# A change to a kernel

A Trainium2 kernel in raw Bass. Each change is traced through the code before it is run; then its result is given, and at the end why.

## The inputs

From the reference program:

~~~python
D_MODEL = 2048
BATCH = 1
SEQ = 256
DEPTH = 1
SGU_WIDTH = D_MODEL // 2
SGU_CHUNK = 128
SGU_GROUPS = 8
SGU_GROUP_DIM = SGU_WIDTH // SGU_GROUPS
HY_WIDTH = D_MODEL // 2
HY_ORDER = 2
HY_SHORT = 3
HY_EMB = 33
HY_BANDS = (HY_EMB - 1) // 2
HY_FILTER_HIDDEN = 64
HY_DIRS = 2
HY_DECAY_TARGET = 1e-2
HY_FAST_DECAY = 0.3
HY_SLOW_DECAY = 1.5
HY_FILTER_INIT_SCALE = 0.05
N_BRANCHES = 2
D_FF = 4 * D_MODEL
IN_WIDTH = 2 * SGU_WIDTH + (HY_ORDER + 1) * HY_WIDTH + N_BRANCHES * D_MODEL
N_MOD = 6
DEEPNORM_ALPHA = (2.0 * DEPTH) ** 0.25
DEEPNORM_BETA = (8.0 * DEPTH) ** -0.25
LN_EPS = 1e-5
DEPTH_2 = 2
N_MIXERS = 4
WIDTH = D_MODEL
EPS = 1e-6
CONV_WIDTH = 31
HG_HEAD_DIM = 128
HG_HEADS = WIDTH // HG_HEAD_DIM
HG_CHUNK = 64
DA_HEAD_DIM = 128
DA_HEADS = WIDTH // (2 * DA_HEAD_DIM)
DA_V_DIM = 2 * DA_HEAD_DIM
ROPE_THETA = 500000.0
ROPE_DIM = DA_HEAD_DIM // 4
Q_BLOCK = 128
FN_GROUPS = 8
FN_GROUP_DIM = WIDTH // FN_GROUPS
N_CONV = len(range(0, DEPTH_2, N_MIXERS))
def setup_inputs(seed=0):
    out = dict(first_inputs(seed))
    for name, value in second_inputs(seed + 1).items():
        if name != "x":
            out[name + "_2"] = value
    return out
def setup_inputs(seed=0):
    import zlib
    import numpy as np
    out = dict(_drawn_inputs(seed))
    spreads = {}
    factors = {'b_ada': 5.045,
     'b_in': 8.0,
     'sgu_ln_g': 8.0,
     'sgu_ln_b': 41.454,
     'sgu_b': 8.0,
     'hy_conv_b': 8.0,
     'hy_w1': 5.436,
     'hy_b1': 8.0,
     'hy_w2': 4.649,
     'hy_b2': 8.0,
     'hy_freq': 8.0,
     'hy_w3': 4.556,
     'b_o': 5.813,
     'b_m1': 8.0,
     'b_m2': 5.63,
     'conv_norm_2': 3.957,
     'conv_dw_b_2': 2.985,
     'conv_ln_g_2': 5.181,
     'conv_ln_b_2': 5.761,
     'hgrn_o_norm_2': 46.968,
     'hgrn_norm_2': 3.548,
     'hgrn_lb_fwd_2': 3.014,
     'hgrn_lb_bwd_2': 3.115}
    for name, (base, spread) in spreads.items():
        noise = np.random.default_rng([zlib.crc32(name.encode()), seed]).standard_normal(out[name].shape)
        drawn = base * np.exp(spread * noise) if base else spread * noise
        out[name] = __import__('jax').numpy.asarray(drawn.astype(out[name].dtype))
    for name, factor in factors.items():
        out[name] = (out[name] * factor).astype(out[name].dtype)
    return out
~~~

## The kernel

This version passes the check below. Parts that the changes do not touch are left out, as marked.

~~~python
import math
from collections import deque
from contextlib import ExitStack
import numpy as np
import concourse.bass as bass
from concourse import mybir
F32 = mybir.dt.float32
F32R = mybir.dt.float32r
U8 = mybir.dt.uint8
ACT = mybir.ActivationFunctionType
ALU = mybir.AluOpType
P = 128
T = 256
D = 2048
ALPHA = 2.0 ** 0.25
RING = 4
NSPLIT = 4
NTRIPLE = 9
NEARLY = 3
ZH, ZU, ZV, ZG = 16, 0, 8, 40
def columns():
    at, off = {}, 0
    for name, n in (("c", 16), ("b_ada", 96), ("b_in", 72), ("sgu_ln_g", 8), ("sgu_ln_b", 8),
                    ("hy_conv_w", 72), ("hy_conv_b", 24), ("hy_skip", 16), ("b_o", 16),
                    ("ln1_g", 16), ("ln1_b", 16), ("b_m1", 64), ("b_m2", 16), ("ln2_g", 16), ("ln2_b", 16),
                    ("conv_norm_2", 16), ("conv_dw_2", 31 * 16), ("conv_dw_b_2", 16), ("conv_ln_g_2", 16),
                    ("conv_ln_b_2", 16), ("hgrn_norm_2", 16), ("hgrn_lb_fwd_2", 32), ("hgrn_lb_bwd_2", 32),
                    ("hgrn_o_norm_2", 1)):
        at[name] = (off, n)
        off += n
    return at, off
COLS, NCOLS = columns()
def shape_constants():
    f = np.float32
    L = T
# ... lines 36 to 60 left out
class Program:
    def __init__(self, nc, sem):
        self.nc = nc
        self.sem = sem
        self.queue = {e: [] for e in ("PE", "ACT", "DVE", "POOL", "SP")}
        self.now = {}
        self.count = {}
        self.phase("p0")
    def phase(self, name):
        for e in ("PE", "ACT", "DVE", "POOL"):
            self.now[e] = self.sem(f"{name}_{e}")
            self.count[self.now[e].name] = 0
    def op(self, engine, fn, *waits, signal=True):
        token = None
        if signal:
            s = self.now[engine]
            self.count[s.name] += 1
            token = (s, self.count[s.name])
        self.queue[engine].append((flat(waits), fn, token and (token[0], 1)))
        return token
    def dma(self, engine, sem, out, in_, *waits):
        self.count[sem.name] = self.count.get(sem.name, 0) + 16
        token = (sem, self.count[sem.name])
        self.queue[engine].append((flat(waits), lambda e: e.dma_start(out, in_), (sem, 16)))
        return token
    def emit(self, engine, eng):
        known = {}
        for waits, fn, inc in self.queue[engine]:
            for s, v in waits:
                if known.get(s.name, 0) < v:
                    eng.wait_ge(s, v)
                    known[s.name] = v
            if fn is None:
                continue
            ins = fn(eng)
            if inc:
                ins.then_inc(*inc)
def flat(waits):
    out = []
    for w in waits:
        if w is None:
            continue
        if isinstance(w, list):
            out += flat(w)
        else:
            out.append(w)
    return out
def build(nc, d, out):
    ctx = ExitStack()
    with ctx:
        _build(nc, ctx, d, out)
def _build(nc, ctx, d, out):
    def sb(name, shape, dt=F32):
        return ctx.enter_context(nc.sbuf_tensor(name, shape, dt))
    def sem(name):
        return ctx.enter_context(nc.semaphore(name))
# ... lines 117 to 121 left out
    with nc.sbuf_tensor("Ah", [P, 16, T], F32R) as Ah, nc.sbuf_tensor("Al", [P, 16, T], F32R) as Al:
        pass
    AF = sb("AF", [P, 2, 4096])
    with nc.sbuf_tensor("Bh", [P, 32, T], F32R) as Bh, nc.sbuf_tensor("Bl", [P, 32, T], F32R) as Bl:
        pass
    BF = sb("BF", [P, 64, T])
    XR = sb("XR", [P, 16, T])
    vec = sb("vec", [P, NCOLS])
    mod = sb("mod", [P, 96])
    ident = sb("ident", [P, P])
    ones = sb("ones", [P, 3, P])
    masks = sb("masks", [P, 8, P], U8)
    tmpA = [sb(f"tmpA{i}", [P, T]) for i in range(4)]
    misc = sb("misc", [P, 5760])
    ps = [ctx.enter_context(nc.psum_tensor(f"ps{i}", [P, 512], F32)) for i in range(8)]
    def col(name, i=0):
        o = COLS[name][0] + i
        return vec[:, o:o + 1]
    s_const = sem("s_const")
    s_scr = [sem(f"s_scr{i}") for i in range(2)]
    maskf = misc[:, 2048:3072].rearrange("p (a b) -> p a b", a=8)
    for dst, name in ((vec, "vec"), (ident, "k_ident")):
        k_tok = dma("SP", s_const, dst[:], d[name])
    for j, n in enumerate((1.0, 1.0 / 1024, 1.0 / 2048)):
        t_ones = op("DVE", lambda e, j=j, n=n: e.memset(ones[:, j, :], n))
    KC = [k_tok, t_ones]
    order = []
    def stream(name, n, parts=(0, 1)):
        for part in parts:
            order.append((name, n, part))
# ... lines 152 to 184 left out
    def load():
        while ring_free and st["dma"] < len(order):
            j = st["dma"]
            name, n, part = order[j]
            i, freed = ring_free.popleft()
            slot_of[j] = i
            arrived[j] = dma("SP", s_ring[i], ring[i][:], d[name][n][:, 8 * part:8 * part + 8, :], freed)
            st["dma"] += 1
    def split_upto(i):
        while st["split"] <= min(i, len(order) - 1):
# ... lines 195 to 200 left out
            freed = half_free.get(h - NSPLIT)
            t1 = op("ACT", lambda e, hi=hi, src=src: e.copy(hi[:], src), arrived[h], freed)
            t2 = op("DVE", lambda e, hi=hi, lo=lo, src=src: e.tensor_tensor(lo[:], src, hi[:].bitcast(F32), ALU.subtract),
                    arrived[h], t1, freed)
# ... lines 205 to 211 left out
    def run_later(part):
        if part == 0:
            todo = list(later)
            del later[:]
            for f in todo:
                f()
            for g in tasks:
                next(g, None)
        for g in list(ticks):
            if next(g, 0) == 0:
                ticks.remove(g)
    def flush():
        while later:
            todo = list(later)
            del later[:]
            for f in todo:
                f()
    def mm_block(dst, kind, rhs, first, last, *waits, halves_of=(0, 1), hold=None):
        tok = None
        for part in halves_of:
# ... lines 232 to 237 left out
            def tile(k, h=h, part=part, hi=hi, lo=lo, last_half=last_half):
                xh, xl, xw = rhs(8 * part + k)
                w0 = [half_ready[h], xw, list(waits)] if k == 0 else [xw]
                s0 = first and part == halves_of[0] and k == 0
                for n, (a, x) in enumerate(((hi, xh), (hi, xl), (lo, xh))):
                    t = op("PE", lambda e, a=a, x=x, s=s0 and n == 0, z=last_half and k == 7 and n == 2:
                           e.matmul(dst, a[:, k, :], x, start=s, stop=z),
                           w0 if n == 0 else [], signal=(k == 7 and n == 2))
                if k == 7:
                    half_free[h] = st["done"] = t
                return t
# ... lines 249 to 255 left out
    def split_operand(hi, lo, src, *waits, low="POOL"):
        t1 = op("ACT", lambda e: e.copy(hi, src), *waits)
        t2 = op(low, lambda e: e.tensor_tensor(lo, src, hi.bitcast(F32), ALU.subtract), t1)
        return [t1, t2]
    main_free = [None, None, None]
    st["bank"] = 0
    def bank():
        st["bank"] = (st["bank"] + 1) % 3
        return st["bank"]
    tmp_free = [None] * 4
    st["tmp"] = 0
    def tmp():
        st["tmp"] = (st["tmp"] + 1) % 4
        return st["tmp"]
    def lagged(hi, lo, ready, low, *free):
        pend = []
        def high(i, x, t):
            pend[i][2] = op("ACT", lambda e: e.copy(hi(i), tmpA[x][:]), t, *free)
        def rest(i, x, t):
            ready[i] = tmp_free[x] = [t, op(low(i), lambda e: e.tensor_tensor(
                lo(i), tmpA[x][:], hi(i).bitcast(F32), ALU.subtract), t, *free)]
        def push(i, x, t):
            pend.append([i, x, t])
            if i >= 1:
                high(*pend[i - 1])
            if i >= 2:
                rest(*pend[i - 2])
            if i == 15:
                high(*pend[15])
                rest(*pend[14])
                rest(*pend[15])
        return push
    Ahi, Alo = lambda i: Ah[:, i, :], lambda i: Al[:, i, :]
    def Bop(ready, base=0):
        return lambda k: (Bh[:, base + k, :], Bl[:, base + k, :], ready[base + k])
    def Aop(ready):
        return lambda k: (Ah[:, k, :], Al[:, k, :], ready[k])
# ... lines 293 to 295 left out
    t_cond = op("DVE", lambda e: e.tensor_tensor(cnd[:], condx, vec[:, COLS["c"][0]:COLS["c"][0] + 16], ALU.mult), t)
    ada = {"n": 0, "at": 0, "read": {}, "last": {}, "mod": None}
    s_ada = [sem(f"s_ada{i}") for i in range(8)]
    ada_slots = [AF[:, (2 + i) // 4, (2 + i) % 4 * 1024:(2 + i) % 4 * 1024 + 1024] for i in range(6)]
# ... lines 300 to 302 left out
    def ada_load():
        j = ada["at"]
        if j >= 192:
            return
        i = j % len(ada_slots)
        ada_here[j] = dma("SP", s_ada[i], ada_slots[i], d["w_ada"][j // 2].rearrange("p a b -> p (a b)")[
            :, 1024 * (j % 2):1024 * (j % 2) + 1024], ada_free[i])
        ada["at"] += 1
    def ada_add(acc):
        j = ada["n"]
# ... lines 313 to 322 left out
        if k == 15:
            g = j // 16
            def reduce():
                bk = bank()
                for c in range(8):
                    tp = op("PE", lambda e, c=c: e.matmul(ps[bk][:, c:c + 1], acc[:, c * P:c * P + P], ones[:, 0, 0:1],
                                                          start=True, stop=True), t, main_free[bk], KC, signal=c == 7)
                ada["read"][id(acc)] = tp
                o = COLS["b_ada"][0] + 8 * g
                main_free[bk] = ada["mod"] = op("DVE", lambda e: e.tensor_tensor(
                    mod[:, 8 * g:8 * g + 8], ps[bk][:, 0:8], vec[:, o:o + 8], ALU.add), tp, KC)
            later.append(reduce)
    def ada_next(acc, upto):
        if ada["n"] < upto:
            ada_load()
            ada_add(acc)
# ... lines 339 to 352 left out
    def filter_loads(names):
        for name in names:
            dst = {"k_dft": dft, "k_feats": feats, "hy_w1": w1, "hy_w2": w2, "hy_b": hb, "hy_w3": w3,
                   "k_window": win}[name]
            fw[name] = dma("SP", s_f[name], dst, d[name], t_cond if name == "k_dft" else None)
    kscr = nc.dram_tensor("kscr", [2, 4, P, 1024], F32, kind="Internal").ap()
    TWO_PI = 2.0 * math.pi
# ... lines 360 to 362 left out
    MAGIC = 12582912.0
    def sine_layer(dst, pre, bcol, *waits):
        t = op("DVE", lambda e: e.tensor_scalar(ha, pre, hb[:, bcol:bcol + 1], hb[:, 2:3], ALU.add, ALU.mult), *waits)
        rel = t
        t = op("DVE", lambda e: e.tensor_scalar(hn, ha, 1.0 / TWO_PI, MAGIC, ALU.mult, ALU.add), t)
        t = op("DVE", lambda e: e.tensor_scalar(hn, hn, MAGIC, None, ALU.subtract), t)
        for c in (C1, C2, C3):
            t = op("DVE", lambda e, c=c: e.scalar_tensor_tensor(ha, hn, -c, ha, ALU.mult, ALU.add), t)
        t = op("DVE", lambda e: e.tensor_scalar(ha, ha, 3.1415925, -3.1415925, ALU.min, ALU.max), t)
        return op("ACT", lambda e: e.activation(dst, ha, ACT.Sin), t), rel
    def filters():
        t = op("PE", lambda e: e.matmul(ps[4][0:64, 0:256], w1, feats, start=True, stop=True),
               [fw[n] for n in ("hy_w1", "k_feats", "hy_w2", "hy_b")])
        yield
        t, rel = sine_layer(h1, ps[4][0:64, 0:256], 0, t, fw["hy_b"])
        yield
        yield
        t = op("PE", lambda e: e.matmul(ps[4][0:64, 0:256], w2, h1, start=True, stop=True), t, rel)
        yield
        t2, rel = sine_layer(h2, ps[4][0:64, 0:256], 1, t)
        yield
        yield
        free = [None, rel, None]
# ... lines 386 to 388 left out
        def windowed():
            t, tt, n, b, u = pend.pop(0)
            free[u] = op("DVE", lambda e: e.tensor_tensor(
                hw[:, tt, n * 512:n * 512 + 512], ps[b][:], win[:, tt, (n % 2) * 512:(n % 2) * 512 + 512],
                ALU.mult), t, fw["k_window"])
            done.append(free[u])
        for tt in range(2):
            for n in range(8):
                b = 3 + i % 3
                t = op("PE", lambda e, tt=tt, n=n, b=b: e.matmul(ps[b][:], h2[:, tt * P:tt * P + P],
                                                                 w3[:, n * 512:n * 512 + 512], start=True, stop=True),
                       t2, free[i % 3], fw["hy_w3"])
                if pend:
# ... lines 402 to 410 left out
        for c in range(4):
            for tt in range(2):
# ... lines 413 to 417 left out
                tb = op("POOL", lambda e, f=f, g=g: e.tensor_tensor(f, f, g, ALU.add), ta)
                tc = op("ACT", lambda e, g=g, tm=tm: e.copy(g, tm), tb)
                hsd[c // 2] += [tb, tc]
                over.append(tc)
# ... lines 422 to 424 left out
        free = [list(free)] * 3
        i = 0
        for o in range(2):
            for q in range(4):
                u = (4 * o + q) % 2
                parts = []
                for ri in range(2):
                    b = 3 + i % 3
                    for m in range(2):
                        for tt in range(2):
                            src = hw[:, tt, ri * 2048 + o * 1024 + q * 256:ri * 2048 + o * 1024 + q * 256 + 256]
                            t = op("PE", lambda e, b=b, m=m, tt=tt, ri=ri, src=src: e.matmul(
                                ps[b][:, m * 256:m * 256 + 256], dft[:, 2 * ri + tt, m * P:m * P + P], src,
                                start=tt == 0, stop=tt == 1), [hsd[o], free[i % 3], fw["k_dft"]] if m + tt == 0 else [],
                                signal=(m + tt == 2))
                    free[i % 3] = op("ACT", lambda e, b=b, u=u, ri=ri: e.copy(
                        ksb[:, u, ri * 512:ri * 512 + 512], ps[b][:]), t, kfree[u], done[-1])
                    parts.append(free[i % 3])
# ... lines 443 to 453 left out
    for j in range(64):
        if ada["at"] < 64:
            ada_load()
        if j == 1:
# ... lines 458 to 508 left out
    BI = lambda n: col("b_in", n)
    filt_free = filters.done
    def conv_chain(i, src, taps, dst, bias_ap, *waits):
        w = [col("hy_conv_w", 24 * j + i) for j in range(3)]
        t = op("DVE", lambda e: e.tensor_scalar(dst, src[:, 0:256], w[0], bias_ap, ALU.mult, ALU.add), *waits)
        for j in (1, 2):
            t = op("DVE", lambda e, j=j: e.scalar_tensor_tensor(dst, src[:, j:j + 256], w[j], dst, ALU.mult, ALU.add), t)
        return t
# ... lines 517 to 523 left out
    def hyena():
# ... lines 525 to 527 left out
        for o in range(2):
            for q in range(4):
                tk = dma("POOL", s_k, khat, kscr[o, q], filters.stored, filters.done, k_free, t_h_all)
                for tt in range(2):
                    for c in range(2):
                        t = op("PE", lambda e, tt=tt, c=c, q=q: e.transpose(
                            ps[4][:, tt * 256 + c * P:tt * 256 + c * P + P], zh(2 * q + c)[:, tt * P:tt * P + P],
                            ident[:]), [zh_ready[2 * q], zh_ready[2 * q + 1], bfree[4], KC], signal=tt + c == 2)
                bfree[4] = t_ut = op("ACT", lambda e: e.copy(ut.rearrange("p a c -> p (a c)"), ps[4][:]), t, ut_free)
                yield
                toks = []
                for ri in range(2):
                    for m in range(2):
                        for tt in range(2):
                            t = op("PE", lambda e, ri=ri, m=m, tt=tt: e.matmul(
                                ps[5 + ri][:, m * 256:m * 256 + 256], dft[:, 2 * ri + tt, m * P:m * P + P],
                                ut[:, tt, :], start=tt == 0, stop=tt == 1), [t_ut, bfree[5 + ri], fw["k_dft"]],
# ... lines 545 to 558 left out
                for ch in range(2):
                    n = 0
                    for m in range(2):
                        for y, base in ((yr, 4), (yi, 6)):
                            t = op("PE", lambda e, ch=ch, m=m, y=y, base=base, n=n: e.matmul(
                                ps[7][:, ch * 256:ch * 256 + 256], y[:, m * 256 + ch * P:m * 256 + ch * P + P],
                                dft[:, base + m, :], start=n == 0, stop=n == 3), [a, c, bfree[7]], signal=n == 3)
# ... lines 566 to 580 left out
    def ln_mean(i, n, row, tile, bankap, ready, free, out):
        out["mean"] = op("PE", lambda e: e.matmul(bankap, ones[:, row, :], tile, start=i == 0, stop=i == n - 1),
                         ready, KC, free)
    sm = sb("sm", [P, 16])
    t_eps = [op("DVE", lambda e, j=j, v=v: e.memset(sm[:, j:j + 1], v)) for j, v in enumerate((1e-5, 1e-6))]
    def square_sums(bk, i, n, row, sq, *waits):
        return op("PE", lambda e: e.matmul(ps[bk][:, 0:256], ones[:, row, :], sq, start=i == 0, stop=i == n - 1), *waits)
    def rsqrt_rows(bk, scale, eps, dst, *waits):
        eps = sm[:, 0:1] if eps == 1e-5 else sm[:, 1:2]
        t = op("ACT", lambda e: e.activation(dst, ps[bk][:, 0:256], ACT.Sqrt, scale=scale, bias=eps), t_eps, *waits)
        yield
        rsqrt_rows.done = op("DVE", lambda e: e.reciprocal(dst, dst), t)
    def layer_norm(group, tiles, n, gs, row, eps, sq, stat, mean, vb, t_mean, ready, var_free, after):
        sqf = [None, None]
        subs = []
        for g in range(n // gs):
# ... lines 597 to 601 left out
            subs.append(ts)
            tq = op("ACT", lambda e, ap=ap, sa=sa: e.activation(sa.rearrange("p (a b) -> p a b", a=gs), ap, ACT.Square),
                    ts, sqf[g % 2])
            for i in range(gs):
                t = square_sums(vb, g * gs + i, n, row, sa[:, i * T:i * T + T], tq, var_free)
            sqf[g % 2] = t
            if (g * gs) % 4 == 0:
# ... lines 609 to 625 left out
    def sgu():
        vn = {}
        def after(i, t):
            vn[i] = op("DVE", lambda e: e.tensor_scalar(vv(i), vv(i), col("sgu_ln_g", i), col("sgu_ln_b", i),
                                                        ALU.mult, ALU.add), t)
        t_mu = op("ACT", lambda e: e.copy(statb[:, 0:256], ps[3][:, 0:256]), vstat["mean"])
        yield from layer_norm(lambda g: vv(g).unsqueeze(1), vv, 8, 1, 1, 1e-5, sgu_sq,
                              statb[:, 256:512], statb[:, 0:256], 3, t_mu, v_ready, t_mu, after)
# ... lines 634 to 638 left out
        for g in range(9):
            if g < 8:
# ... lines 641 to 643 left out
                for n in range(2):
                    t = op("PE", lambda e, g=g, n=n: e.transpose(ps[3][:, n * P:n * P + P],
                                                                 vv(g)[:, n * P:n * P + P], ident[:]), vn[g], bf)
                t_cp = op("ACT", lambda e: e.copy(sgu_sq[0], ps[3][:, 0:256]), t, t_mm.get(g - 1),
                          layer_norm.stat_free)
                yield
                for n in range(2):
                    t2 = op("PE", lambda e, n=n, g=g: e.matmul(ps[3][:, 256 + n * P:256 + n * P + P], vt[n], wst[g % 2],
                                                               start=True, stop=True), t_cp, tw)
                t_mm[g] = t2
                x = tmp()
# ... lines 655 to 664 left out
    for i, n in enumerate(n_in):
        bk = bank()
        dst = ps[bk][:, 0:256]
        t = mm_block(dst, "w_in", Aop(h_ready), True, True, main_free[bk])
        if ZH <= n < ZH + 24:
            j = n - ZH
# ... lines 671 to 706 left out
    for k in range(17):
        if k < 16:
            src, w = (uu(k), u_ready[k]) if k < 8 else (zh(k - 8), zh_ready[k - 8])
            ab_hi[k] = src, w, op("ACT", lambda e, k=k, src=src: e.copy(Ah[:, k, :], src), w, t_in_done)
        if k >= 1:
            src, w, t1 = ab_hi[k - 1]
# ... lines 713 to 717 left out
    for n in range(16):
        bk = bank()
        ya, yb = ps[bk][:, 0:256], ps[bk][:, 256:512]
        mm_block(ya, "w_ab", Aop(ab), True, True, main_free[bk], halves_of=(0,))
        t = mm_block(yb, "w_ab", Aop(ab), True, True, halves_of=(1,))
        x, y = tmp(), tmp()
        t1 = op("DVE", lambda e, x=x, ya=ya, n=n: e.tensor_tensor(tmpA[x][:], ya, gate(n), ALU.mult), t, g_ready[n],
# ... lines 725 to 757 left out
    def mean_later(n, free, tile=xt, ready=xr_ready):
        later.append(lambda: ln_mean(n, 16, 2, tile(n), mean_ap, ready[n], free, lnst))
# ... lines 760 to 771 left out
    def after1(i, t):
        x = tmp()
        if i % 2:
            t1 = op("DVE", lambda e: e.tensor_scalar(tmpA[x][:], XR[:, i, :], gp[:, i:i + 1], gp[:, 16 + i:17 + i],
                                                     ALU.mult, ALU.add), t, t_gp, tmp_free[x])
        else:
            t1 = op("ACT", lambda e: e.activation(tmpA[x][:], XR[:, i, :], ACT.Identity, scale=gp[:, i:i + 1],
                                                  bias=gp[:, 16 + i:17 + i]), t, t_gp, tmp_free[x])
        xr_ready[i] = t1
        push1(i, x, t1)
# ... lines 782 to 784 left out
    def late_gain():
        for i in range(16):
            xr_ready[i] = op("POOL", lambda e, i=i: e.tensor_scalar(XR[:, i, :], XR[:, i, :], col("ln1_g", i),
                                                                    col("ln1_b", i), ALU.mult, ALU.add), xr_ready[i])
            yield
# ... lines 790 to 792 left out
    for half in range(2):
        r_ready = {}
        for n in range(32):
            bk = bank()
            dst = ps[bk][:, 0:256]
            t = mm_block(dst, "w_m1", Aop(a_ready), True, True, main_free[bk])
            x = tmp()
            t = op("ACT", lambda e, x=x, dst=dst, n=n, half=half: e.activation(
                tmpA[x][:], dst, ACT.Relu, bias=col("b_m1", 32 * half + n)), t, tmp_free[x])
            main_free[bk] = t
            t = op("DVE", lambda e, x=x: e.tensor_tensor(tmpA[x][:], tmpA[x][:], tmpA[x][:], ALU.mult), t)
            r_ready[n] = tmp_free[x] = split_operand(Bh[:, n, :], Bl[:, n, :], tmpA[x][:], t, b_free)
            ada_next(acc2, 192)
        flush()
        if half == 0:
            del tasks[:]
            for i in range(2):
                ring_free.append((RING + i, ada_free[i]))
            t_gb2 = op("DVE", lambda e: e.tensor_tensor(gb[:, 16:32], mod[:, 80:96], vec[:, bm2:bm2 + 16], ALU.mult),
                       ada["mod"])
        for n in range(16):
            rhs = [Bop(r_ready, 0), Bop(r_ready, 16)]
            residual("w_m2", rhs, n, 2, mod[:, 80 + n:81 + n], gb[:, 16 + n:17 + n] if half == 0 else None,
                     ALPHA if half == 0 else 1.0, xr_ready[n], t_gb2)
            if half:
                mean_later(n, layer_norm.mean_free)
        b_free = st["done"]
    flush()
    def square(i, ready, free):
        k = i % 2
        tq = op("ACT", lambda e: e.activation(lsq[0][:, k * T:k * T + T], XR[:, i, :], ACT.Square), ready,
                square.free[k])
        square.free[k] = lnst["mean"] = square_sums(7, i, 16, 2, lsq[0][:, k * T:k * T + T], tq, free)
    square.free = [None, None]
    def rms(gain, ready, a_free):
        for _ in rsqrt_rows(7, 1.0, 1e-6, rstd, lnst["mean"], layer_norm.stat_free):
            pass
        t = rms.bank_free = rsqrt_rows.done
        made = {}
        push = lagged(Ahi, Alo, made, lambda i: "POOL" if i % 3 == 1 else "DVE", a_free)
        for i in range(16):
            x = tmp()
            t2 = op("DVE", lambda e, i=i, x=x: e.scalar_tensor_tensor(tmpA[x][:], XR[:, i, :], col(gain, i),
                                                                    rstd, ALU.mult, ALU.mult), t,
                    tmp_free[x], ready[i])
            push(i, x, t2)
        return made
    def after2(i, t):
        xr_ready[i] = op("ACT", lambda e: e.activation(XR[:, i, :], XR[:, i, :], ACT.Identity, scale=col("ln2_g", i),
                                                       bias=col("ln2_b", i)), t)
        square(i, xr_ready[i], layer_norm.mean_free)
    for _ in layer_norm(xg, xt, 16, 4, 2, 1e-5, lsq, rstd, mean_ap, 6, lnst["mean"], xr_ready,
                        layer_norm.var_free, after2):
        pass
    pr.phase("p6")
    a_ready = rms("conv_norm_2", xr_ready, b_free)
    cpad = [misc[:, 2048 + 288 * i:2048 + 288 * i + 286] for i in range(2)]
    cacc = [misc[:, 2624 + 256 * i:2880 + 256 * i] for i in range(2)]
    pacc = [misc[:, 3136 + 256 * i:3392 + 256 * i] for i in range(2)]
    NTMP = 6
    ptmp = [misc[:, 3648 + 256 * i:3904 + 256 * i] for i in range(NTMP)]
    pt_free = [None] * NTMP
    st["pt"] = 0
    NPOOL = 14
    cz = [op("DVE", lambda e, i=i, c=c: e.memset(cpad[i][:, c:c + 15], 0.0), xr_ready[15]) for i in range(2)
          for c in (0, 271)]
    cz += [rms.bank_free]
    cp_free = [None, None]
    y_ready, sz_ready = {}, {}
    def taps(n, tv):
        cp, ca, pa, o = cpad[n % 2], cacc[n % 2], pacc[n % 2], BF[:, n, :]
        tap = lambda j: col("conv_dw_2", 16 * j + n)
        free = cp_free[n % 2]
        nd = 31 - NPOOL
        acc = {}
        tp = None
        steps = 6
        for step in range(steps):
            for j in range(nd + NPOOL * step // steps, nd + NPOOL * (step + 1) // steps):
                y, w = pa, [tv, free]
                if tp is not None:
                    st["pt"] = (st["pt"] + 1) % NTMP
                    y, w = ptmp[st["pt"]], [tv, pt_free[st["pt"]]]
                t1 = op("ACT", lambda e, y=y, j=j: e.activation(y, cp[:, j:j + 256], ACT.Copy, scale=tap(j)), w)
                if tp is None:
                    tp = t1
                else:
                    tp = pt_free[st["pt"]] = op("POOL", lambda e, y=y: e.tensor_tensor(pa, pa, y, ALU.add), t1, tp)
            for j in range(nd * step // steps, nd * (step + 1) // steps):
                if j == 0:
                    acc[0] = op("DVE", lambda e: e.tensor_scalar(o, cp[:, 0:256], tap(0), col("conv_dw_b_2", n),
                                                                 ALU.mult, ALU.add), tv, b_free)
                elif j == 1:
                    acc[1] = op("DVE", lambda e: e.tensor_scalar(ca, cp[:, 1:257], tap(1), None, ALU.mult), tv, free)
                else:
                    a = ca if j % 2 else o
                    acc[j % 2] = op("DVE", lambda e, a=a, j=j: e.scalar_tensor_tensor(
                        a, cp[:, j:j + 256], tap(j), a, ALU.mult, ALU.add), acc[j % 2])
            if step == steps - 1:
                ta = op("DVE", lambda e: e.tensor_tensor(o, o, ca, ALU.add), acc[0], acc[1])
                y_ready[n] = cp_free[n % 2] = op("POOL", lambda e: e.tensor_tensor(o, o, pa, ALU.add), ta, tp)
            yield
        yield
        yield
        ln_mean(n, 16, 2, o, mean_ap, y_ready[n], rms.bank_free, lnst)
    c_ready = {}
    def conv_norm():
        for _ in range(4):
            yield
        yield from layer_norm(lambda g: BF[:, 4 * g:4 * g + 4, :], lambda i: BF[:, i, :], 16, 4, 2, 1e-6, lsq,
                              rstd, mean_ap, 6, lnst["mean"], y_ready, layer_norm.var_free,
                              c_ready.__setitem__)
    for n in n_cv:
        bk = bank()
        dst = ps[bk][:, 0:256]
        t = mm_block(dst, "conv_w_in_2", Aop(a_ready), True, True, main_free[bk])
        if 16 <= n < 32:
            xb = tmp()
            t_sig = op("ACT", lambda e, xb=xb, dst=dst: e.activation(tmpA[xb][:], dst, ACT.Sigmoid), t, tmp_free[xb])
            main_free[bk] = t_sig
        elif n < 16:
            t = op("DVE", lambda e, cp=cpad[n % 2], dst=dst, xb=xb: e.tensor_tensor(cp[:, 15:271], dst, tmpA[xb][:],
                                                                                  ALU.mult),
                   t, t_sig, cp_free[n % 2], cz)
            main_free[bk] = tmp_free[xb] = t
            ticks.append(taps(n, t))
        else:
            xs = tmp()
            t = op("ACT", lambda e, xs=xs, dst=dst: e.activation(tmpA[xs][:], dst, ACT.Sigmoid), t, tmp_free[xs])
            main_free[bk] = tmp_free[xs] = sz_ready[n - 32] = op("DVE", lambda e, n=n, xs=xs, dst=dst: e.tensor_tensor(
                BF[:, n - 16, :], tmpA[xs][:], dst, ALU.mult), t, b_free)
            if n == 32 + NTRIPLE + 1:
                ticks.append(conv_norm())
    for g in ticks:
        for _ in g:
            pass
    del ticks[:]
    t_cv_done = st["done"]
    y_norm = c_ready
    c_ready = {}
    push = lagged(lambda i: Bl[:, i, :], lambda i: Bl[:, 16 + i, :], c_ready, lambda i: "POOL" if i % 3 == 1 else "DVE",
                  b_free)
    made = {}
    for i in range(18):
        if i < 16:
            x = tmp()
            made[i] = x, op("ACT", lambda e, i=i, x=x: e.activation(
                tmpA[x][:], BF[:, i, :], ACT.Silu, scale=col("conv_ln_g_2", i), bias=col("conv_ln_b_2", i)), y_norm[i],
                tmp_free[x])
        if 1 <= i <= 16:
            x, t = made[i - 1]
            t = op("DVE", lambda e, i=i - 1, x=x: e.tensor_tensor(tmpA[x][:], tmpA[x][:], BF[:, 16 + i, :], ALU.mult), t,
                   sz_ready[i - 1])
            push(i - 1, x, t)
    def add_to_x(n, dst, t):
        return op("DVE", lambda e: e.tensor_tensor(XR[:, n, :], XR[:, n, :], dst, ALU.add), t, xr_ready[n])
    def add_residual(kind, rhs, n):
        bk = bank()
        dst = ps[bk][:, 0:256]
        t = mm_block(dst, kind, rhs, True, True, main_free[bk])
        main_free[bk] = xr_ready[n] = add_to_x(n, dst, t)
    a_ready = {}
    push8 = lagged(Ahi, Alo, a_ready, lambda i: "DVE", t_cv_done)
    def next_operand(n):
        square(n, xr_ready[n], [layer_norm.mean_free, layer_norm.var_free])
        x = tmp()
        push8(n, x, op("ACT", lambda e: e.activation(tmpA[x][:], XR[:, n, :], ACT.Copy, scale=col("hgrn_norm_2", n)),
                       xr_ready[n], tmp_free[x]))
    for n in range(16):
        add_residual("conv_w_out_2", lambda k: (Bl[:, k, :], Bl[:, 16 + k, :], c_ready[k]), n)
        later.append(lambda n=n: next_operand(n))
    flush()
    t_co_done = st["done"]
    pr.phase("p8")
    for _ in rsqrt_rows(7, 1.0, 1e-6, rstd, lnst["mean"], layer_norm.stat_free):
        pass
    t_rms = rsqrt_rows.done
    lbt = misc[:, 512:640]
    t_lb = []
    for k, name in enumerate(("hgrn_lb_fwd_2", "hgrn_lb_bwd_2")):
        o = COLS[name][0]
        dif = misc[:, 640 + 16 * k:656 + 16 * k]
        t = op("DVE", lambda e, o=o, dif=dif: e.tensor_tensor(dif, vec[:, o + 16:o + 32], vec[:, o:o + 16],
                                                              ALU.subtract), t_co_done)
        for s, sign in enumerate((1.0, -1.0)):
            t_lb.append(op("ACT", lambda e, k=k, s=s, sign=sign, dif=dif: e.activation(
                lbt[:, 32 * k + 16 * s:32 * k + 16 * s + 16], dif, ACT.Sigmoid, scale=sign), t))
    one_row = misc[:, 768:1024]
    t_one = op("DVE", lambda e: e.memset(one_row, 1.0), t_co_done)
    ecum = [[misc[:, 2200 + 260 * (2 * u + k):2200 + 260 * (2 * u + k) + 257] for k in range(2)] for u in range(2)]
    t_e0 = [op("DVE", lambda e, u=u, k=k: e.memset(ecum[u][k][:, 0:1], 0.0), t_co_done) for u in range(2)
            for k in range(2)]
    szb = [misc[:, 3400:3656], misc[:, 3656:3912], misc[:, 0:256]]
    osq = [misc[:, 4000 + 256 * u:4256 + 256 * u] for u in range(2)]
    ost = [misc[:, 4600 + 256 * u:4856 + 256 * u] for u in range(2)]
    oraw = [misc[:, 5120 + 256 * u:5376 + 256 * u] for u in range(2)]
    sig = [misc[:, 1024:1536], misc[:, 1536:2048]]
    slot = lambda u, i, n=1: BF[:, (16 if u == 0 else 48) + i:(16 if u == 0 else 48) + i + n, :].rearrange(
        "p a b -> p (a b)")
    z_free = [t_rms] * 3
    free = {(n, u): t_co_done for n in ("k", "q", "i", "e", "E", "o") for u in range(2)}
    sig_free = t_co_done
    bank_last = {b: t_rms for b in (3, 4, 5, 6, 7)}
    o_ready = {}
    halvings = (128, 64, 32, 16, 8, 4, 2, 1, 0)
    def head(hd, r):
        u = hd % 2
        q, vf = slot(u, 0), slot(u, 4)
        kk = [slot(u, 1), slot(u, 2)]
        E = [slot(u, 6, 2), slot(u, 8, 2)]
        Kp = [slot(u, 10 + i) for i in range(3)]
        Qp = [slot(u, 13 + i) for i in range(3)]
        A = slot(u, 4, 2).rearrange("p (a s t) -> p a s t", a=2, s=2)
        V = slot(u, 3)
        e_free = [None, free["E", u]]
        kq_free = [free["q", u]] * 3
        diff, made, score, done = {}, {}, {}, []
        split = lambda ap, h: ap.rearrange("p (n s h) -> p n s h", s=2, h=h)
        def differences(li):
            h, v = halvings[li], li % 2
            nb = T // (2 * h)
            Ev = E[v].rearrange("p (k n s h) -> p k n s h", k=2, s=2, h=h)
            ts = []
            for k in range(2):
                inc = split(ecum[u][k][:, 1 - k:257 - k], h)
                ref = ecum[u][k][:, h:h + 2 * h * (nb - 1) + 1:2 * h] if nb > 1 else ecum[u][k][:, h:h + 1]
                ref = ref.unsqueeze(2).to_broadcast([P, nb, h])
                for s in range(2):
                    a0, a1 = (ref, inc[:, :, s, :]) if s == 0 else (inc[:, :, s, :], ref)
                    ts.append(op("DVE", lambda e, a0=a0, a1=a1, k=k, s=s: e.tensor_tensor(
                        Ev[:, k, :, s, :], a0, a1, ALU.subtract), r["e0"], r["e1"], e_free[v]))
            diff[li] = free["e", u] = ts
        def scaled(li):
            h, w, v = halvings[li], li % 3, li % 2
            if not h:
                t = op("POOL", lambda e: e.tensor_tensor(Kp[w], kk[0], kk[1], ALU.add), r["k0"], r["k1"], kq_free[w])
                made[li] = Kp[w], q, [r["q"], t]
                free["k", u] = [t, made[li - 1][2]]
                return
            Ev = E[v].rearrange("p (k n s h) -> p k n s h", k=2, s=2, h=h)
            t = op("ACT", lambda e: e.activation(E[v], E[v], ACT.Exp), diff[li])
            tq = []
            for dst, src, k, s in ((Kp[w], kk[0], 0, 0), (Kp[w], kk[1], 1, 1), (Qp[w], q, 1, 0), (Qp[w], q, 0, 1)):
                tq.append(op("POOL", lambda e, dst=split(dst, h), src=split(src, h), k=k, s=s: e.tensor_tensor(
                    dst[:, :, s, :], src[:, :, s, :], Ev[:, k, :, s, :], ALU.mult), t, r["q"], r["k0"], r["k1"],
                    kq_free[w]))
            e_free[v] = free["E", u] = tq
            made[li] = Kp[w], Qp[w], tq
        def scores(li):
            h, b = halvings[li], 4 + li % 2
            Ku, Qu, tq = made[li]
            for s in range(2):
                x = 1 - s if h == 128 else s
                t = op("PE", lambda e, s=s, x=x, Ku=Ku, Qu=Qu: e.matmul(
                    ps[b][:, s * P:s * P + P], Ku[:, s * P:s * P + P], Qu[:, x * P:x * P + P], start=True, stop=True),
                    tq, bank_last[b])
            score[li] = kq_free[li % 3] = free["q", u] = t
        def place(li):
            h, b = halvings[li], 4 + li % 2
            if h == 128:
                t = op("ACT", lambda e: e.copy(slot(u, 5), ps[b][:, 0:256]), score[li], free["o", u])
            else:
                mk = masks[:, li - 1, :].unsqueeze(1).to_broadcast([P, 2, P])
                pv = ps[b][:, 0:256].rearrange("p (s t) -> p s t", s=2)
                t = op("DVE", lambda e: e.copy_predicated(A[:, 0, :, :], mk, pv), score[li], t_mask, done, r["v"])
            done.append(t)
            bank_last[b] = t
        t_ln = op("ACT", lambda e: e.activation(E[0], E[0], ACT.Ln), r["f"])
        yield
        for k in range(2):
            r[f"e{k}"] = e_free[0] = op("DVE", lambda e, k=k: e.tensor_tensor_scan(
                ecum[u][k][:, 1:257], one_row, slot(u, 6 + k), 0.0, ALU.mult, ALU.add), t_ln, t_one, t_e0,
                free["e", u])
        LAG = 3
        for step in range(9 + LAG + 2):
            if step == 3:
                for n in range(2):
                    t = op("PE", lambda e, n=n: e.transpose(ps[6][:, n * P:n * P + P], vf[:, n * P:n * P + P],
                                                            ident[:]), r["i"], bank_last[6])
                t_tr = t
            if step == 4:
                r["v"] = bank_last[6] = op("ACT", lambda e: e.copy(V, ps[6][:, 0:256]), t_tr, free["o", u])
            if 0 <= step - LAG - 1 < 9:
                place(step - LAG - 1)
            if 0 <= step - 1 < 9:
                scaled(step - 1)
            if step < 8:
                differences(step)
            if 0 <= step - LAG < 9:
                scores(step - LAG)
            yield
        for tt in range(2):
            for s in range(2):
                t = op("PE", lambda e, tt=tt, s=s: e.matmul(
                    ps[3][:, tt * P:tt * P + P], V[:, s * P:s * P + P],
                    A[:, 0 if s == tt else 1, s, :], start=s == 0, stop=s == 1), r["v"], done, bank_last[3])
        free["o", u] = free["i", u] = t
        yield
        t_sq = op("ACT", lambda e: e.activation(osq[u], ps[3][:, 0:256], ACT.Square), t)
        t_o = bank_last[3] = op("ACT", lambda e: e.copy(oraw[u], ps[3][:, 0:256]), t)
        yield
        t = square_sums(7, 0, 1, 0, osq[u], t_sq, bank_last[7])
        yield
        yield from rsqrt_rows(7, 1.0 / 128, 1e-6, ost[u], t)
        bank_last[7] = t = rsqrt_rows.done
        t = op("DVE", lambda e: e.scalar_tensor_tensor(oraw[u], oraw[u], col("hgrn_o_norm_2"), ost[u], ALU.mult,
                                                       ALU.mult), t, t_o)
        t = z_free[hd % 3] = op("DVE", lambda e: e.tensor_tensor(oraw[u], oraw[u], szb[hd % 3], ALU.mult), t, r["z"])
        yield
        o_ready[hd] = split_operand(Bh[:, hd, :], Bl[:, hd, :], oraw[u], t, t_co_done)
        free["w", u] = o_ready[hd]
    for hd in range(16):
        u = hd % 2
        r = {}
        for part in (1, 2, 4, 0, 3):
            if part == 2:
                dst = ps[bk][:, 256:512]
            else:
                bk = bank()
                dst = ps[bk][:, 0:256]
            t = mm_block(dst, "hgrn_w_in_2", Aop(a_ready), True, True, main_free[bk])
            if part in (1, 2):
                both, bkk = ps[bk][:], bk
            elif part == 4:
                ta = op("DVE", lambda e, both=both: e.tensor_tensor(
                    sig[0].rearrange("p (a b) -> p a b", a=2), both.rearrange("p (a b) -> p a b", a=2),
                    rstd.unsqueeze(1).to_broadcast([P, 2, T]), ALU.mult), t, t_rms, sig_free)
                main_free[bkk] = ta
                zb = szb[hd % 3]
                tz = main_free[bk] = op("DVE", lambda e, dst=dst, zb=zb: e.tensor_tensor(zb, dst, rstd, ALU.mult), t,
                                        t_rms, z_free[hd % 3])
                t1 = op("ACT", lambda e: e.activation(sig[1], sig[0], ACT.Sigmoid, scale=-1.0), ta, sig_free)
                t0 = op("ACT", lambda e: e.activation(sig[0], sig[0], ACT.Sigmoid), ta, t1)
                x = tmp()
                t2 = op("ACT", lambda e, x=x, zb=zb: e.activation(tmpA[x][:], zb, ACT.Sigmoid), tz, tmp_free[x])
                r["f"] = []
                for k in range(2):
                    lb = lbt[:, 32 * k + hd:32 * k + hd + 1]
                    om = lbt[:, 32 * k + 16 + hd:32 * k + 17 + hd]
                    w = sig[0][:, 256 * k:256 * k + 256]
                    t = op("DVE", lambda e, w=w, lb=lb, om=om: e.tensor_scalar(w, w, om, lb, ALU.mult, ALU.add), t0, t_lb)
                    r["f"].append(op("DVE", lambda e, w=w, u=u, k=k: e.tensor_scalar(
                        slot(u, 6 + k), w, 2.0 ** -64, None, ALU.max), t, free["E", u]))
                for k in range(2):
                    om = lbt[:, 32 * k + 16 + hd:32 * k + 17 + hd]
                    sig_free = r[f"k{k}"] = op("DVE", lambda e, u=u, k=k, om=om: e.tensor_scalar(
                        slot(u, 1 + k), sig[1][:, 256 * k:256 * k + 256], om, None, ALU.mult), t1, free["k", u], t_lb)
                r["z"] = tmp_free[x] = op("POOL", lambda e, x=x, zb=zb: e.tensor_tensor(zb, tmpA[x][:], zb, ALU.mult),
                                          t2, tz)
                ticks.append(head(hd, r))
            else:
                n = "q" if part == 0 else "i"
                r[n] = main_free[bk] = op("DVE", lambda e, dst=dst, u=u, part=part: e.tensor_tensor(
                    slot(u, 0 if part == 0 else 4), dst, rstd, ALU.mult), t, t_rms, free[n, u],
                    free["o", u] if n == "i" else None)
    s_out = sem("s_out")
    outs = []
    held = []
    for n, part in n_out:
        if n < NEARLY:
            dst = ps[n][:, 0:256]
            mm_block(dst, "hgrn_w_out_2", Bop(o_ready), part == 0, part == 1, main_free[n], halves_of=(part,),
                     hold=held if part else None)
            if (n, part) == (NEARLY - 1, 1):
                while ticks:
                    run_later(1)
                for m, finish in enumerate(held):
                    main_free[m] = xr_ready[m] = add_to_x(m, ps[m][:, 0:256], finish())
        elif part:
            st["bank"] = n % 3 - 1
            add_residual("hgrn_w_out_2", Bop(o_ready), n)
        if part and n % 2 == 1 and n >= NEARLY:
            a = 0 if n == 3 else n - 1
            outs.append(dma("SP", s_out, out[:, a:n + 1, :], XR[:, a:n + 1, :], [xr_ready[i] for i in range(a, n + 1)]))
    pr.queue["SP"].append(([outs[-1]], None, None))
    assert st["use"] == len(order) and ada["n"] == 192
    block = ctx.enter_context(nc.Block())
    @block.sync
    def _(eng):
        pr.emit("SP", eng)
    @block.gpsimd
    def _(eng):
        pr.emit("POOL", eng)
    @block.scalar
    def _(eng):
        pr.emit("ACT", eng)
    @block.vector
    def _(eng):
        pr.emit("DVE", eng)
    @block.tensor
    def _(eng):
        pr.emit("PE", eng)
_BLOCKS = ("w_in", "w_o", "w_m1", "w_m2", "conv_w_in_2", "conv_w_out_2", "hgrn_w_in_2", "hgrn_w_out_2")
def _blocks(w):
    k, n = w.shape
    return np.ascontiguousarray(w.reshape(k // D, 16, P, n // P, P).transpose(3, 0, 2, 1, 4)).reshape(-1, P, 16, P)
def _layout(inputs):
    a = {n: np.asarray(v) for n, v in inputs.items()}
    o = {n: _blocks(a[n][0]) for n in _BLOCKS}
    o["w_ada"] = np.ascontiguousarray(a["w_ada"][0].reshape(8, 2, P, 12, 1024).transpose(3, 0, 2, 1, 4)).reshape(
        96, P, 16, P)
    o["w_ab"] = _blocks(np.concatenate([a["w_branch_a"][0], a["w_branch_b"][0]], axis=0))
    cols = []
    for name, (_, n) in COLS.items():
        cols.append(np.asarray(a[name]).reshape(n, P).T)
    o["vec"] = np.ascontiguousarray(np.concatenate(cols, axis=1))
    o["x"] = np.ascontiguousarray(a["x"][0].reshape(T, 16, P).transpose(2, 1, 0)).reshape(P, 16 * T)
    o["sgu_w"] = np.ascontiguousarray(a["sgu_w"][0].transpose(2, 0, 1)).reshape(P, 8 * P)
    o["sgu_b"] = np.ascontiguousarray(a["sgu_b"][0])
    o["hy_w1"] = np.ascontiguousarray(a["hy_w1"][0])
    o["hy_w2"] = np.ascontiguousarray(a["hy_w2"][0])
    o["hy_w3"] = np.ascontiguousarray(a["hy_w3"][0])
    o["hy_b"] = np.ascontiguousarray(np.stack([a["hy_b1"][0], a["hy_b2"][0], a["hy_freq"][0]], axis=1))
    o.update(shape_constants())
    return o
def kernel(**inputs):
    import concourse.bacc as _bacc
    from concourse.bass_utils import run_bass_kernel_spmd as _run
    arrays = _layout(inputs)
    nc = _bacc.Bacc("TRN2", target_bir_lowering=False, num_devices=1)
    d = {n: nc.dram_tensor("in_" + n, v.shape, mybir.dt.from_np(v.dtype), kind="ExternalInput").ap()
         for n, v in arrays.items()}
    out = nc.dram_tensor("out_0", (P, 16, T), F32, kind="ExternalOutput").ap()
    build(nc, d, out)
    r = _run(nc, [{"in_" + n: v for n, v in arrays.items()}], core_ids=[0])
    got = r.results[0]["out_0"]
    return np.ascontiguousarray(got.transpose(2, 1, 0)).reshape(1, T, D)
~~~

## The check

Each version is built for the chip and then run in the instruction-level simulator with its race detector on. The run must end, and the outputs must be finite and agree with the reference within bounds. A version can fail by a data race, a semaphore race, a deadlock, NaN or inf, wrong values, a read of memory that it has not written, or a refusal by the build. The simulator fills memory that was never written with NaN and refuses most reads of bytes that still belong to an earlier tile.

## Change 1, to the kernel above

~~~diff
--- before.py
+++ after.py
@@ -992,7 +992,7 @@
     z_free = [t_rms] * 3
     free = {(n, u): t_co_done for n in ("k", "q", "i", "e", "E", "o") for u in range(2)}
     sig_free = t_co_done
-    bank_last = {b: t_rms for b in (3, 4, 5, 6, 7)}
+    bank_last = {b: t_rms for b in range(3, 8)}
     o_ready = {}
     halvings = (128, 64, 32, 16, 8, 4, 2, 1, 0)
     def head(hd, r):
@@ -1039,7 +1039,7 @@
             e_free[v] = free["E", u] = tq
             made[li] = Kp[w], Qp[w], tq
         def scores(li):
-            h, b = halvings[li], 4 + li % 2
+            h, b = halvings[li], 4 + li % 3
             Ku, Qu, tq = made[li]
             for s in range(2):
                 x = 1 - s if h == 128 else s
@@ -1048,7 +1048,7 @@
                     tq, bank_last[b])
             score[li] = kq_free[li % 3] = free["q", u] = t
         def place(li):
-            h, b = halvings[li], 4 + li % 2
+            h, b = halvings[li], 4 + li % 3
             if h == 128:
                 t = op("ACT", lambda e: e.copy(slot(u, 5), ps[b][:, 0:256]), score[li], free["o", u])
             else:
@@ -1067,11 +1067,11 @@
         for step in range(9 + LAG + 2):
             if step == 3:
                 for n in range(2):
-                    t = op("PE", lambda e, n=n: e.transpose(ps[6][:, n * P:n * P + P], vf[:, n * P:n * P + P],
-                                                            ident[:]), r["i"], bank_last[6])
+                    t = op("PE", lambda e, n=n: e.transpose(ps[3][:, n * P:n * P + P], vf[:, n * P:n * P + P],
+                                                            ident[:]), r["i"], bank_last[3])
                 t_tr = t
             if step == 4:
-                r["v"] = bank_last[6] = op("ACT", lambda e: e.copy(V, ps[6][:, 0:256]), t_tr, free["o", u])
+                r["v"] = bank_last[3] = op("ACT", lambda e: e.copy(V, ps[3][:, 0:256]), t_tr, free["o", u])
             if 0 <= step - LAG - 1 < 9:
                 place(step - LAG - 1)
             if 0 <= step - 1 < 9:
@@ -1081,6 +1081,7 @@
             if 0 <= step - LAG < 9:
                 scores(step - LAG)
             yield
+        yield
         for tt in range(2):
             for s in range(2):
                 t = op("PE", lambda e, tt=tt, s=s: e.matmul(
~~~

### Trace

1. The diff, in order.
 - `bank_last` initialiser: `range(3, 8)` in place of `(3, 4, 5, 6, 7)`; keys 3 to 7, all `t_rms`.
 - `scores` and `place`: bank `4 + li % 3` in place of `4 + li % 2`, so banks 4, 5, 6.
 - Steps 3 and 4 of `head`: the transposes of `vf` and the copy to `V` move from `ps[6]` to `ps[3]`, with `bank_last[3]`.
 - One extra `yield` before the final matmuls, which write `ps[3]`.

2. Initialiser. The keys and values are identical. Bank 3 is now first touched by head 0's transposes and bank 6 by head 0's `scores(2)`; both wait on `t_rms`. Banks 0 to 2 belong to `bank()`. The printed conv and rms code uses 6 and 7: `layer_norm(... mean_ap, 6, ...)`, `square_sums(7, ...)`. `ln_mean` on `mean_ap` is freed by `rms.bank_free`, the reciprocal that waits for bank 7's reader. The printed earlier users of `ps[3]` are filters and the sgu, whose results feed the matmuls that precede `t_rms`. No earlier reader of bank 3 is left open in the printed lines.

3. Bank rotation inside a head. `scores(li)` is recorded at step li+3 and `place(li)` at step li+4, with `place` ahead of `scores` in each step.
 - Step 3: `scores(0)`, bank 4. Step 4: `place(0)` reads 4, `scores(1)` writes 5. Step 5: `place(1)`, then `scores(2)` writes 6.
 - Step 6: `place(2)`, then `scores(3)` writes bank 4, waiting on `bank_last[4]`, which `place(0)` (ACT) set.
 - Middle, step 8: `scores(5)` writes 6 and waits on `place(2)` (DVE).
 - Last: `scores(8)` at step 11 writes 6 after `place(5)`; `place(8)` at step 12 reads 6.
 Writer and reader compute the same `b`. Each PE write into a bank waits on the last reader of that bank, which is what the PSUM page of the Trainium skill asks for by bank.

4. Did any buffer rely on the shorter wait, `place(li-2)` before `scores(li)`? `Kp` and `Qp` rotate by `li % 3` under `kq_free[w]`, set by `scores`. `E[v]` is held by `e_free[v]`. `A[:, 0]` is written under `done` and `r["v"]`, and the other half of `A`, `slot(u, 5)`, under `free["o", u]`. `q` is held by `free["q", u]`. All are explicit tokens; none goes through the bank.

5. Accumulation bits. Each score matmul has `start=True, stop=True`, the two halves of a bank being separate single-matmul groups. In bank 3 the final groups run tt=0 s=0, s=1, then tt=1, so one closes before the next clears the bits. Transposes come before the first start. No group is open across another start.

6. Timing of `head`. `run_later` advances each generator once, and the place where `mm_block` calls it is left out. The printed reads pin the rate: the head is appended after part 4, `scaled(0)` (second call plus one, segment 3) needs `r["q"]`, set after part 0, and step 3 (segment 5) needs `r["i"]`, set after part 3. One call per half fits: two segments per block, ten per head. Segment 1 is `t_ln`; step n is segment n+2; step 13 is segment 15. Now segment 16 is empty, 17 has the final matmuls, 18 `t_sq`/`t_o`, 19 the square sums, 20 Sqrt, 21 the reciprocal and products, 22 the split.

7. Can two heads interleave badly in bank 3? Head h at segment s runs beside head h+1 at s-10, the older head first.
 - h segment 15: head h+1 transposes (its 5), waiting on `bank_last[3]`, which is h-1's `t_o` (h's segment 8).
 - h segment 16: h does nothing; h+1 copies to `V` and sets `bank_last[3]`.
 - h segment 17: the final matmuls wait on `bank_last[3]`, that copy.
 - h segment 18: `t_sq`, then `t_o`, which sets `bank_last[3]`.
 - h segment 25: head h+2 transposes, waiting on `t_o`.
 Without the extra yield, the finals at segment 16 would be recorded ahead of the copy and overwrite the transposed data; the yield closes it.
 Ends: head 0's transposes wait on `t_rms`; head 1's wait on head 0's copy; head 15's final matmuls wait on head 14's `t_o`. `t_sq` precedes `t_o` on ACT, and both count on one semaphore, so waiting for `t_o`'s value covers it.

8. Banks 4 to 6 across heads. Head h's last place is at segment 14; h+1's first score is at h's segment 15, bank 4, waiting on `place(6)`. `scores(1)` and `scores(2)` of h+1 wait on `place(7)` and `place(8)`. Closed.

9. Does the one-segment delay make a main-loop read see a stale token? `free["o", u]` and `free["i", u]` are set at segment 17; head h+2 records its `i` write after its segment 4, h's 24. `z_free` is set at 21 and read for h+3, about segment 30. `bank_last[7]` is set at 21; h+1's square sums are at h's 29.

10. `oraw[u]` has no explicit token against its reuse. Head h's POOL split reading it is recorded at segment 22. Head h+2's `t_o` depends on its final matmuls, then `done`, then scores, then POOL products, first recorded at its segment 3, h's 23. That is still after the split, and those tokens are larger counts on the same POOL semaphore, so they include the split's increment. The margin fell from two segments to one but holds. `ost[u]` and `osq[u]` are covered by the same chain through their earlier readers.

11. The tail. After head 15's part 3, head 15 is at segment 4, head 14 at 14 and head 13 would be at 24, so it is finished (22 needed). Does an output block read `o_ready[14]` too early? Before block (0,1) at most the three part-0 blocks of n < 3 can have ticked, putting head 14 at 17. It needed 21 before and needs 22 now, so it is absent either way; the hold must already cover it, with its lines left out. `while ticks: run_later(1)` drains both heads before `finish()`. Part 0 needs only heads 0 to 7.

12. Deadlock: every new wait names a token recorded earlier, so no cycle can form. Operands: PE writes, ACT and DVE reads of fp32 PSUM in `[P, 256]`; the new banks are the same shape.

13. Forecast: a pass. The riskiest new access is the final matmul group into `ps[3]`, now shared with the next head's transposes. It is closed by the added `yield` together with `bank_last[3]` being set by the copy to `V`. The residual doubt is the cadence in the left-out part of `mm_block` and the hold.

Verdict before the run: it passes the check (chance of passing: 93 in 100).

### Result

The version passed the check.

## Why change 1 passed

A near version failed with a data race:

~~~text
PsumBankConflict: PSUM bank conflict (core 0): PE WRITE(ps4) and the earlier Activation READ(ps4) both use PSUM bank 4, partitions 0-31, and nothing orders them: the earlier instruction is Activation instruction #1398 and engine PE is only synchronized with Activation instructions through #1395.
Prior Instruction I-7927 : ACT TensorCopy wait:S[p8_PE]>=15 out=[dt.float32@BF_set+5376:[[16384, 128], [1, 256]]] in=[dt.float32@ps4_set:[[512, 128], [1, 256]]]  update:S[p8_ACT]++1
[cut]
~~~

From that version to this one (the hunks that bear on the fault; one other is left out):

~~~diff
--- before.py
+++ after.py
@@ -993,6 +993,5 @@
     free = {(n, u): t_co_done for n in ("k", "q", "i", "e", "E", "o") for u in range(2)}
     sig_free = t_co_done
-    bank_last = {b: t_rms for b in (3, 6, 7)}
-    score_free = [t_rms] * 4
+    bank_last = {b: t_rms for b in range(3, 8)}
     o_ready = {}
     halvings = (128, 64, 32, 16, 8, 4, 2, 1, 0)
@@ -1041,22 +1040,22 @@
             made[li] = Kp[w], Qp[w], tq
         def scores(li):
-            h, b, at = halvings[li], li % 4, ps[4 + li % 2][:, li // 2 % 2 * 256:li // 2 % 2 * 256 + 256]
+            h, b = halvings[li], 4 + li % 3
             Ku, Qu, tq = made[li]
             for s in range(2):
                 x = 1 - s if h == 128 else s
                 t = op("PE", lambda e, s=s, x=x, Ku=Ku, Qu=Qu: e.matmul(
-                    at[:, s * P:s * P + P], Ku[:, s * P:s * P + P], Qu[:, x * P:x * P + P], start=True, stop=True),
-                    tq, score_free[b])
+                    ps[b][:, s * P:s * P + P], Ku[:, s * P:s * P + P], Qu[:, x * P:x * P + P], start=True, stop=True),
+                    tq, bank_last[b])
             score[li] = kq_free[li % 3] = free["q", u] = t
         def place(li):
-            h, b, at = halvings[li], li % 4, ps[4 + li % 2][:, li // 2 % 2 * 256:li // 2 % 2 * 256 + 256]
+            h, b = halvings[li], 4 + li % 3
             if h == 128:
-                t = op("ACT", lambda e: e.copy(slot(u, 5), at), score[li], free["o", u])
+                t = op("ACT", lambda e: e.copy(slot(u, 5), ps[b][:, 0:256]), score[li], free["o", u])
             else:
                 mk = masks[:, li - 1, :].unsqueeze(1).to_broadcast([P, 2, P])
-                pv = at.rearrange("p (s t) -> p s t", s=2)
+                pv = ps[b][:, 0:256].rearrange("p (s t) -> p s t", s=2)
                 t = op("DVE", lambda e: e.copy_predicated(A[:, 0, :, :], mk, pv), score[li], t_mask, done, r["v"])
             done.append(t)
-            score_free[b] = t
+            bank_last[b] = t
         t_ln = op("ACT", lambda e: e.activation(E[0], E[0], ACT.Ln), r["f"])
         yield
@@ -1069,9 +1068,9 @@
             if step == 3:
                 for n in range(2):
-                    t = op("PE", lambda e, n=n: e.transpose(ps[6][:, n * P:n * P + P], vf[:, n * P:n * P + P],
-                                                            ident[:]), r["i"], bank_last[6])
+                    t = op("PE", lambda e, n=n: e.transpose(ps[3][:, n * P:n * P + P], vf[:, n * P:n * P + P],
+                                                            ident[:]), r["i"], bank_last[3])
                 t_tr = t
             if step == 4:
-                r["v"] = bank_last[6] = op("ACT", lambda e: e.copy(V, ps[6][:, 0:256]), t_tr, free["o", u])
+                r["v"] = bank_last[3] = op("ACT", lambda e: e.copy(V, ps[3][:, 0:256]), t_tr, free["o", u])
             if 0 <= step - LAG - 1 < 9:
                 place(step - LAG - 1)
~~~

The easiest break is a PE score write into a bank whose previous block is still being read. Now `h, b = halvings[li], 4 + li % 3` gives each of three consecutive scores its own bank, and the matmul waits on `tq, bank_last[b]`. `place` sets that token with `bank_last[b] = t`, so `scores(3)` waits for `place(0)`, the last reader of bank 4. The transposes moved to `ps[3]`, which leaves bank 6 to the scores.

The near version put two scores in one bank, `ps[4 + li % 2][:, li // 2 % 2 * 256:...]`, but kept tokens per half: `score_free[b]` with `b = li % 4`. `scores(2)` therefore waited on `score_free[2]`, not on `place(0)`. The message's ACT read writes `BF_set+5376`, which is 21 × 256, slot 16 + 5, so it is the `slot(u, 5)` copy of an even head, `place(0)`; its wait for only 15 counts of `p8_PE` makes that head 0. The PE write is likely `scores(2)`, into the other half of bank 4. PE was synchronised with ACT only through #1395, and the read is #1398.

The message and the Trainium skill's PSUM page give the same rule: order by bank and 32-partition quadrant, not by bytes. Per that page, disjoint columns of one bank still collide on trn2. This version on a chip: not run.

The trace in hindsight. Step 3 decided it, with step 7 for bank 3.

Step 6 is false in "The printed reads pin the rate": `r["q"]` and `r["i"]` only bound it from above, at most two segments in the part 0 block and four by the end of part 3. The two per block used afterwards is an assumption.

Step 10 is false in "The margin fell from two segments to one": the final matmuls wait on all of `done`, so the chain reaches the POOL add of `scaled(8)`, segment 11 of head h+2, or 31 of head h. The margin went from 10 (31 − 21) to 9 (31 − 22).

Steps 6 to 11 rest on the left-out ticking in `mm_block`, step 2 partly on left-out users. The result shows, for the simulator, that the left-out cadence and hold keep this version correct; a pass does not by itself fix the rate.

To carry over. When PSUM score buffers are rotated or packed, check that every PE write waits for the last reader of the whole bank, not just of its own columns, directly or through a later token that covers it, and that a bank taken over from another use has that user's last read covered in the same way.
